# A change to a kernel

A Trainium2 kernel in Tile. Each change is traced through the code before it is run; then its result is given, and at the end why.

## The inputs

From the reference program:

~~~python
D_MODEL = 1024
BATCH = 1
SEQ = 256
DEPTH = 2
GRID_W = 64
CTX_LEN = 256
N_MIXERS = 2
N_A_LAYERS = (DEPTH + 1) // 2
N_B_LAYERS = DEPTH // 2
D_FF = 2816
N_MOD = 9
EPS = 1e-6
ROPE_BASE = 10000.0
Q_BLOCK = 128
NEG_INF = -1e30
A_HEADS = 8
A_HEAD_DIM = 64
A_V_DIM = 2 * A_HEAD_DIM
A_QKV_COLS = 3 * A_HEADS * A_V_DIM
A_WIDTH = A_HEADS * A_V_DIM
B_Q_HEADS = 16
B_KV_HEADS = 4
B_HEAD_DIM = 64
B_GROUP = B_Q_HEADS // B_KV_HEADS
B_QKV_COLS = (B_Q_HEADS + 2 * B_KV_HEADS) * B_HEAD_DIM
B_WIDTH = B_Q_HEADS * B_HEAD_DIM
WINDOW = 128
BAND_BLOCK = 128
N_BRANCH = 4
A_HEADS_2 = 4
A_HEAD_DIM_2 = 128
A_WIDTH_2 = A_HEADS_2 * A_HEAD_DIM_2
IDX_HEADS = 4
IDX_DIM = 64
TOPK_MAX = 256
CB_WIDTH = 512
CB_CONV = 31
CC_WIDTH = 512
CC_CONV = 3
SB_HEADS = 4
SB_HEAD_DIM = 128
SB_WIDTH = SB_HEADS * SB_HEAD_DIM
FFN_CONV = 3
ROPE_THETA = 500000.0
ROT_FRACTION_DIV = 4
BLOCK_Q = 128
NORM_EPS = 1e-6
N_IN = sum(SPLIT_SIZES)
_drawn_inputs = setup_inputs
def setup_inputs(seed=0):
    out = dict(first_inputs(seed))
    for name, value in second_inputs(seed + 1).items():
        if name != "x":
            out[name + "_2"] = value
    return out
def setup_inputs(seed=0):
    import zlib
    import numpy as np
    out = dict(_drawn_inputs(seed))
    spreads = {}
    factors = {'b_q_gain': 6.836,
     'b_k_gain': 6.495,
     'b_sink': 8.0,
     'g_qa_2': 7.305,
     'g_ka_2': 6.951,
     'g_kidx_2': 3.006,
     'cb_conv_b_2': 2.858,
     'cb_ln_b_2': 5.791}
    for name, (base, spread) in spreads.items():
        noise = np.random.default_rng([zlib.crc32(name.encode()), seed]).standard_normal(out[name].shape)
        drawn = base * np.exp(spread * noise) if base else spread * noise
        out[name] = __import__('jax').numpy.asarray(drawn.astype(out[name].dtype))
    for name, factor in factors.items():
        out[name] = (out[name] * factor).astype(out[name].dtype)
    return out
~~~

## The kernel

This version passes the check below. Parts that the changes do not touch are left out, as marked.

~~~python
import math
from contextlib import ExitStack, contextmanager
import numpy as np
import concourse.bass as bass
import concourse.tile as tile
from concourse import mybir
from concourse._compat import with_exitstack
F32 = mybir.dt.float32
F32R = mybir.dt.float32r
I32 = mybir.dt.int32
AF = mybir.ActivationFunctionType
OP = mybir.AluOpType
AX = mybir.AxisListType
D = 1024
NC = 8
L = 256
DFF = 2816
NH = DFF // 128
EPS = 1e-6
NEG = -1e30
LAM_INIT = 0.8 - 0.6 * math.exp(-0.3 * 0)
W_IN_AQ, W_IN_AK, W_IN_AV = 0, 512, 1024
W_IN_IDX = 1536
W_IN_GA, W_IN_GB = 1860, 2372
W_IN_CB, W_IN_CC, W_IN_CX = 2884, 3396, 3908
W_IN_SQ, W_IN_SK, W_IN_SV = 4420, 4932, 5444
W_IN_GATE = 5956
ALL = [getattr(mybir.EngineType, e) for e in ("DVE", "Activation", "PE", "SP")]
# ... lines 29 to 33 left out
C_ID, C_COS, C_SIN, C_BAND, C_TRI, C_NEG, C_INV = 0, 128, 256, 384, 640, 768, 896
C_COLS = 896 + 24
# ... lines 36 to 52 left out
    t[:, C_NEG:C_NEG + 128] = -1.0
    for off, rot in ((0, 32), (16, 16)):
        h = rot // 2
        f = np.float32(500000.0) ** (-(np.arange(h, dtype=np.float32) * np.float32(2.0)) / np.float32(rot))
        t[:, C_INV + off:C_INV + off + h] = f.astype(np.float32)
    return t
class Act:
    def __init__(s, room, n, T):
        s.per = 1024 // T
        m = (n + s.per - 1) // s.per
        s.hi = [room((128, s.per, T), F32R) for _ in range(m)]
        s.lo = [room((128, s.per, T), F32R) for _ in range(m)]
    def pair(s, k, sl=slice(None)):
        i, j = divmod(k, s.per)
        return s.hi[i][:, j, sl], s.lo[i][:, j, sl]
class Net:
    def __init__(s, ctx, tc, A, out):
        s.tc, s.nc, s.A, s.out = tc, tc.nc, A, out
        s.n = 0
        pool = lambda name, bufs, **k: ctx.enter_context(tc.tile_pool(name=name, bufs=bufs, **k))
        s.cp = pool("const", 1)
        s.rp = pool("raw", 3)
        s.wp = pool("wparts", 4)
        s.hp = pool("h", 8)
        s.tp = pool("tmp", 4)
        s.sp = pool("small", 8)
        s.mp = pool("misc", 2)
        s.pp = pool("psum", 4, space=bass.MemoryType.PSUM)
        s.late = ExitStack()
        s.cls = "m"
        s.turns = True
        s.bg, s.seen, s.turn, s.every = [], [None, None], 0, 1
    @contextmanager
    def side(s, cls):
        was, s.cls = s.cls, cls
        yield
        s.cls = was
    @contextmanager
    def phase(s, big, tp=1, ts=1, tu=1, **more):
        with s.tc.tile_pool(name=s.nm("phase"), bufs=1) as s.ph:
            s.bufs = dict(big=big, tp=tp, ts=ts, tu=tu, **more)
            yield
            assert not s.bg or all(c == "m" for _, c in s.bg)
    def nm(s, p):
        s.n += 1
        return f"{p}{s.n}"
    def const(s, shape, dt=F32, name="c"):
        n = s.nm(name)
        return s.cp.tile(shape, dt, name=n, tag=n)
    def room(s, tag):
        return lambda shape, dt=F32: s.ph.tile(list(shape), dt, name=s.nm(tag), tag=tag, bufs=s.bufs[tag])
    def big(s, shape, dt=F32):
        return s.room("big")(shape, dt)
    def tmp(s, shape=(128, 512), dt=F32):
        if s.cls == "m":
            return s.tp.tile(list(shape), dt, name=s.nm("tmp"), tag="tm")
        return s.room("t" + s.cls)(shape, dt)
    def small(s, shape, dt=F32):
        return s.sp.tile(list(shape), dt, name=s.nm("sm"), tag="s" + s.cls, bufs=8)
    def ps(s, shape=(128, 512), cls=None):
        cls = cls or s.cls
        return s.pp.tile(list(shape), F32, name=s.nm("ps"), tag="p" + cls, bufs=dict(m=3, p=1, s=2, u=2)[cls])
    def hact(s, n, T):
        return Act(lambda shape, dt: s.hp.tile(list(shape), dt, name=s.nm("h"), tag="h"), n, T)
    def act(s, n, T):
        return Act(s.big, n, T)
    def beside(s, gen, cls="s"):
        s.bg.append((gen, cls))
        return gen
    @contextmanager
    def behind(s, *engines):
        left, found = set(engines), []
        for ins in reversed(s.nc.cur_bb.bb.instructions):
            if not left:
                break
            if ins.engine in left:
                left.remove(ins.engine)
                found.append(ins)
        with ExitStack() as stack:
            for ins in found:
                stack.enter_context(s.tc.issue_after(ins))
            yield
    def pinned(s, gen, *engines):
        while True:
            with s.behind(*engines):
                if next(gen, s) is s:
                    return
            yield
    def step(s, i=0):
        gen, cls = s.bg.pop(i)
        with s.side(cls):
            if next(gen, s) is not s:
                s.bg.insert(len(s.bg) if s.turns else i, (gen, cls))
    def pause(s):
        for _ in range(4):
            yield
    def pump(s):
        s.turn += 1
        for mine in (False, True):
            at = [i for i, (_, cls) in enumerate(s.bg) if (cls == "p") == mine]
            if at and not (mine and s.turn % s.every):
                s.step(at[0])
    def finish(s, gen, until=lambda: False):
        while not until():
            at = [i for i, (g, _) in enumerate(s.bg) if g is gen]
            if not at:
                return
            s.step(at[0])
    def raw(s, src):
        shape = list(src.shape)
        t = s.rp.tile(shape, F32, name=s.nm("raw"), tag="raw")
        s.nc.sync.dma_start(t, src)
        return t
    def wparts(s, view):
        shape = list(view.shape)
        hi = s.wp.tile(shape, F32R, name=s.nm("whi"), tag="whi")
        lo = s.wp.tile(shape, F32R, name=s.nm("wlo"), tag="wlo")
        s.nc.scalar.activation(hi, view, AF.Copy)
        s.nc.vector.tensor_tensor(lo, view, hi.bitcast(F32), OP.subtract)
        return hi, lo
    def mm3(s, o, a, b, first, last):
        mm = s.nc.tensor.matmul
        mm(o, a[0], b[0], start=first, stop=False)
        mm(o, a[0], b[1], start=False, stop=False)
        mm(o, a[1], b[0], start=False, stop=last)
    def split_sb(s, dst, src):
        hi, lo = dst
        s.nc.scalar.activation(hi, src, AF.Copy)
        s.nc.vector.tensor_tensor(lo, src, hi.bitcast(F32), OP.subtract)
    def weights(s, w, row0, K, col0, ncols):
        step, pstep = 2048 // K, 1024 // K
        for c0 in range(0, ncols, step):
            n = min(step, ncols - c0)
            raw = s.raw(w[row0:row0 + 128 * K, col0 + c0:col0 + c0 + n].rearrange("(k p) n -> p k n", p=128))
            for p0 in range(0, n, pstep):
                yield (c0 + p0,) + s.wparts(raw[:, :, p0:min(p0 + pstep, n)])
    def lin_t(s, w, row0, K, col0, ncols, x, T, cb):
        for c0, hi, lo in s.weights(w, row0, K, col0, ncols):
            for j in range(hi.shape[2] // 128):
                o = s.ps((128, T))
                js = slice(j * 128, (j + 1) * 128)
                for k in range(K):
                    s.mm3(o, (hi[:, k, js], lo[:, k, js]), x.pair(k), k == 0, k == K - 1)
                cb(c0 // 128 + j, o)
                s.pump()
    def lin_t_head(s, wg, gcol, wu, ucol, x, ready, on_g, on_u):
        come = (p for w, c in ((wg, gcol), (wu, ucol)) for p in s.weights(w, 0, NC, c, 256))
        parts, o = [next(come)], {}
        def run(i, st):
            if i == len(parts):
                parts.append(next(come))
            if i not in o:
                o[i] = s.ps((128, 2 * L))
            sl = slice(st * L, (st + 1) * L)
            _, hi, lo = parts[i]
            for k in range(NC):
                s.mm3(o[i][:, sl], (hi[:, k, :], lo[:, k, :]), x.pair(k, sl), k == 0, k == NC - 1)
            if not st:
                (on_u if i > 1 else on_g)(i % 2, o[i])
            s.pump()
        s.drain(ready[1])
# ... lines 214 to 217 left out
    def lin_split(s, w, row0, K, x, add, mid):
        parts = list(s.weights(w, row0, K, 0, D))
        pair = [lambda sl, a=a, k=k: a.pair(k, sl) for a, n in x for k in range(n)]
        gen = iter(())
        for st in (1, 0):
# ... lines 223 to 237 left out
    def drain(s, gen):
        for _ in gen:
            pass
    def lin_n(s, x, groups, *jobs, between=()):
        parts, outs = [], []
        for w, col0, ncols, _ in jobs:
            kk = 2048 // ncols if ncols in (256, 512) else 4
            kp = kk // 2
            views = []
            for k0 in range(0, NC, kk):
                raw = s.raw(w[128 * k0:128 * (k0 + kk), col0:col0 + ncols].rearrange("(k p) n -> p k n", p=128))
                for kq in range(0, kk, kp):
                    views.append((k0 + kq, raw[:, kq:kq + kp, :]))
            parts.append(views)
            outs.append({})
        def run(i, g, ti, k0, hi, lo):
            if g not in outs[i]:
                outs[i][g] = s.ps((128, len(groups[g]), jobs[i][2]))
            mm, o, t = s.nc.tensor.matmul, outs[i][g][:, ti, :], groups[g][ti]
            for j in range(hi.shape[1]):
                k = k0 + j
                a = x.pair(k, slice(t * 128, (t + 1) * 128))
                mm(o, a[0], hi[:, j, :], start=k == 0, stop=False)
                mm(o, a[0], lo[:, j, :], start=False, stop=False)
                mm(o, a[1], hi[:, j, :], start=False, stop=k == NC - 1)
        def done(i):
            with s.side("p"):
                jobs[i][3]([outs[i][g] for g in range(len(groups))])
            for g in groups:
                for _ in g:
                    s.pump()
        if all(len(g) == 1 for g in groups):
            for i in range(len(jobs)):
                for k0, v in parts[i]:
                    hi, lo = s.wparts(v)
                    for g in range(len(groups)):
                        run(i, g, 0, k0, hi, lo)
                done(i)
            return
        ready = [[(k0,) + s.wparts(v) for k0, v in p] for p in parts]
        for g in range(len(groups)):
            if g == 1:
                s.drain(between)
            for i in range(len(jobs)):
                for ti in range(len(groups[g])):
                    for part in ready[i]:
                        run(i, g, ti, *part)
                if g == len(groups) - 1:
                    done(i)
    def rsqrt(s, m, n):
        v = s.nc.vector
        y, a = s.small((128, n)), s.small((128, n))
        yi = y.bitcast(I32)
        v.tensor_scalar(yi, m.bitcast(I32), 1, None, op0=OP.logical_shift_right)
        v.tensor_scalar(yi, yi, -1.0, float(0x5F3759DF), op0=OP.mult, op1=OP.add)
        for _ in range(3):
            v.tensor_tensor(a, y, y, OP.mult)
            v.scalar_tensor_tensor(a, a, -0.5, m, op0=OP.mult, op1=OP.mult)
            v.scalar_tensor_tensor(y, a, 1.5, y, op0=OP.add, op1=OP.mult)
        return y
    def mean_eps(s, src, n, scale=1.0):
        m = s.small((128, n))
        s.nc.vector.tensor_scalar(m, src, scale, EPS, op0=OP.mult, op1=OP.add)
        return m
    def col_sums(s, src, w, more=None):
        o = s.ps((128, 2, 2), "s")
        for t in range(2):
            sl = slice(t * 128, (t + 1) * 128)
            s.nc.tensor.matmul(o[:, t, :], src[:, sl], w, start=True, stop=more is None)
            if more is not None:
                s.nc.tensor.matmul(o[:, t, :], more[:, sl], w, start=False, stop=True)
        return o[:, :, 0]
    def row_bcast(s, y):
        o = s.ps((128, L), "s")
        for t in range(2):
            s.nc.tensor.transpose(o[:, t * 128:(t + 1) * 128], y[:, t:t + 1].to_broadcast([128, 128]), s.ident)
        return o
    def square_sums(s, src, n, w):
        acc = s.mp.tile([128, L], F32, name=s.nm("acc"), tag="acc")
        for c in range(n - 1):
            q = acc if c == 0 else s.tmp((128, L))
            s.nc.scalar.activation(q, src(c), AF.Square)
            if c:
                s.nc.vector.tensor_tensor(acc, acc, q, OP.add)
        q = s.tmp((128, L))
        s.nc.scalar.activation(q, src(n - 1), AF.Square)
        return s.col_sums(acc, w, q)
    def watch(s, st):
        s.seen[st] = []
    def see(s, st, c):
        if s.seen[st] is None:
            return
        first = not s.seen[st]
        q = s.mp.tile([128, L], F32, name=s.nm("acc"), tag="acc") if first else s.tmp((128, L))
        s.nc.scalar.activation(q, s.X[st][:, c, :], AF.Square)
        if len(s.seen[st]) == 2:
            acc, last = s.seen[st]
            s.nc.vector.tensor_tensor(acc, acc, last, OP.add)
            s.seen[st].pop()
        s.seen[st].append(q)
    def x_rstd(s, st):
        if s.seen[st] is None:
            s.watch(st)
            for c in range(NC):
                s.see(st, c)
        sums = s.col_sums(s.seen[st][0], s.mean_d, s.seen[st][1])
        s.seen[st] = None
        return s.rsqrt(s.mean_eps(sums, 2), 2)
# ... lines 346 to 360 left out
    def norm_begun(s, *a):
        gen = s.norm_mod(*a)
        next(gen)
        return gen
    def norm_gain(s, g):
        v = s.nc.vector
        raw, h = s.hact(NC, L), s.hact(NC, L)
# ... lines 368 to 373 left out
        r = s.mp.tile([128, 2], F32, name=s.nm("rstd"), tag="rstd")
        v.tensor_copy(r, y)
        rp = s.row_bcast(y)
        rb = s.mp.tile([128, L], F32, name=s.nm("rb"), tag="rb")
        s.nc.scalar.activation(rb, rp, AF.Copy)
        def scaled():
            for c in range(NC):
                t = s.tmp((128, L))
                v.scalar_tensor_tensor(t, s.X[0][:, c, :], g[:, c:c + 1], rb, op0=OP.mult, op1=OP.mult)
                s.split_sb(h.pair(c), t)
                yield
        return raw, r, rb, h, s.beside(scaled(), "m")
    def add_gated(s, l, j):
        def add(m, o, st):
            s.mod_ready(l, j)
            x = s.X[st][:, m, :]
            s.nc.vector.scalar_tensor_tensor(x, o, s.mods[l][:, j * 8 + m, st:st + 1], x, op0=OP.mult, op1=OP.add)
            s.see(st, m)
        return add
    def by_stream(s, T, add):
        def cb(m, o):
            for st in range(T // L):
                add(m, o[:, st * L:(st + 1) * L], st)
        return cb
    def add_plain(s, m, o, scale=1.0):
        x = s.X[0][:, m, :]
        s.nc.vector.scalar_tensor_tensor(x, o, scale, x, op0=OP.mult, op1=OP.add)
        s.see(0, m)
    def ffn(s, first, h, more, T, wg, gcol, wu, ucol, wo, pre, mul, cb, tail=None):
        groups = [[0, 1]] + [list(range(a, a + 4)) for a in range(2, NH, 4)]
        last = None
        for g in groups:
            a = s.act(len(g), T)
            head = g[0] == 0
            x = first if head else h
            for c0 in range(0, len(g), 2):
                got = {}
                def on_g(j, o):
                    got[j] = pre(g[c0 + j], o, head)
                def on_u(j, o):
                    t = s.tmp((128, T))
                    mul(t, got[j], o, head)
                    s.split_sb(a.pair(c0 + j), t)
                if head and T > L:
                    s.lin_t_head(wg, gcol, wu, ucol, x, more, on_g, on_u)
                else:
                    s.lin_t(wg, 0, NC, gcol + 128 * g[c0], 256, x, T, on_g)
                    s.lin_t(wu, 0, NC, ucol + 128 * g[c0], 256, x, T, on_u)
            if head and more and T == L:
                s.finish(more)
            if last is not None:
                s.lin_t(wo, 128 * last[0][0], len(last[0]), 0, D, last[1], T, cb)
            last = g, a
        if tail is None:
            s.watch(0)
            s.lin_t(wo, 128 * last[0][0], len(last[0]), 0, D, last[1], T, cb)
        else:
            s.lin_split(wo, 128 * last[0][0], len(last[0]), [(last[1], len(last[0]))], *tail)
    def silu_t(s, c, o, head):
        t = s.tmp((128, o.shape[1]))
        s.nc.scalar.activation(t, o, AF.Silu)
        return t
    def mul_t(s, dst, g, u, head):
        s.nc.vector.tensor_tensor(dst, g, u, OP.mult)
    def ffn_mod(s, h, ready, T, l, j, wi, wo, after=None):
        add = s.add_gated(l, j + 2)
        nxt = tail = None
        if after:
            nxt = s.hact(NC, T)
            tail = add, lambda: s.norm_mod(nxt, 1, *after)
        with s.phase(big=8):
            s.ffn(h, h, ready, T, wi, 0, wi, DFF, wo, s.silu_t, s.mul_t, s.by_stream(T, add), tail)
        return nxt, after and s.norm_begun(nxt, 0, *after)
    def load_rows(s, items):
        total = sum(a.shape[0] for _, a in items)
        store = s.const((128, total), name="cols")
        at = 0
        for name, a in items:
            s.col[name] = store[:, at:at + a.shape[0]]
            at += a.shape[0]
        batches, cur, n = [], [], 0
        for name, a in items:
            r = 0
            while r < a.shape[0]:
                k = min(128 - n, a.shape[0] - r)
                cur.append((a[r:r + k], n, k))
                n += k
# ... lines 461 to 464 left out
        if n:
            batches.append((cur, n))
        at = 0
        for cur, n in batches:
            st = s.mp.tile([128, 128], F32, name=s.nm("rows"), tag="rows")
# ... lines 470 to 474 left out
            s.nc.tensor.transpose(o[:, :n], st[:n, :], s.ident[:n, :n])
            s.nc.vector.tensor_copy(store[:, at:at + n], o[:, :n])
            at += n
    def bcast_rows(s, name, ap, n, t=None):
        if t is None:
            t = s.const((128, n), name=name)
        s.nc.sync.dma_start(t, bass.AP(tensor=ap.tensor, offset=ap.offset, ap=[[0, 128], [1, n]]))
        return t
    def setup(s):
        nc, A, v = s.nc, s.A, s.nc.vector
        s.col, s.half, s.gain, s.rope = {}, {}, {}, {}
        s.K = s.const((128, C_COLS), name="K")
        nc.sync.dma_start(s.K[:, C_ID:C_COS], A["consts"][:, C_ID:C_COS])
        s.ident = s.K[:, C_ID:C_ID + 128]
        xp = s.late.enter_context(s.tc.tile_pool(name="xctx", bufs=1))
        s.X = [s.const((128, NC, L), name="X"), xp.tile([128, NC, L], F32, name="Xc")]
        s.mean_d = s.const((128, 2), name="md")
        v.memset(s.mean_d, 1.0 / D)
        s.mean_c = s.const((128, 2), name="mc")
        v.memset(s.mean_c, 1.0 / 512)
        r = lambda ap: ap.rearrange("(n p) -> n p", p=128)
        rows = s.load_rows([("c", A["c"].rearrange("o (n p) -> (o n) p", p=128)), ("c_ctx", r(A["c_ctx"]))])
        more = s.load_rows([("ada_b0", r(A["ada_b"][0])), ("subln", A["a_subln_gain"])])
        next(rows)
        next(more)
        for _ in rows:
            pass
        s.late_rows = more, s.load_rows([("ada_b1", r(A["ada_b"][1]))])
        s.csil = s.const((128, NC, 32), name="csil")
        v.memset(s.csil, 0.0)
        nc.scalar.activation(s.csil[:, :, 0], s.col["c"], AF.Silu)
        nc.scalar.activation(s.csil[:, :, 1], s.col["c_ctx"], AF.Silu)
        s.mods = [s.const((128, 72, 2), name=f"mod{l}") for l in range(2)]
        s.ada_gen, s.ada_at = [s.ada(0), s.ada(1, range(4))], [0, 0]
    def load_x(s):
        nc, A = s.nc, s.A
        for _ in range(2):
            next(s.ada_gen[0])
        tiles = []
        for st, name in ((1, "ctx"), (0, "x")):
            for t in range(2):
                raw = s.wp.tile([128, D], F32, name=s.nm("x"), tag="whi")
                nc.sync.dma_start(raw, A[name][0, 128 * t:128 * (t + 1)])
                tiles.append(raw)
        nc.sync.dma_start(s.K[:, C_COS:], A["consts"][:, C_COS:])
        for _ in s.late_rows[0]:
            pass
        for st, raw in ((1, tiles[:2]), (0, tiles[2:])):
            for c in range(0, NC, 2):
                o = s.ps((128, 2, 2, 128), "s")
                for cc in range(2):
                    for t in range(2):
                        nc.tensor.transpose(o[:, cc, t, :], raw[t][:, (c + cc) * 128:(c + cc + 1) * 128], s.ident)
                nc.vector.tensor_copy(s.X[st][:, c:c + 2, :], o.rearrange("p c t q -> p c (t q)"))
    def store_x(s):
        nc = s.nc
        ot = [s.rp.tile([128, D], F32, name=s.nm("raw"), tag="raw") for _ in range(2)]
        for c in range(0, NC, 4):
            for t in range(2):
                o = s.ps((128, 4, 128))
                for cc in range(4):
                    nc.tensor.transpose(o[:, cc, :], s.X[0][:, c + cc, t * 128:(t + 1) * 128], s.ident)
                nc.vector.tensor_copy(ot[t][:, c * 128:(c + 4) * 128], o.rearrange("p c q -> p (c q)"))
                nc.sync.dma_start(s.out[0, t * 128:(t + 1) * 128, c * 128:(c + 4) * 128],
                                  ot[t][:, c * 128:(c + 4) * 128])
    def ada(s, l, steps=range(5)):
        nc, w = s.nc, s.A["ada_w"][l]
        mod, bias = s.mods[l], s.col[f"ada_b{l}"]
        for G in steps:
            n = 2048 if G < 4 else 1024
            q = n // 4
            kk = 2048 // n
            o = s.ps((128, q))
            for k0 in range(0, NC, kk):
                raw = s.raw(w[128 * k0:128 * (k0 + kk), 2048 * G:2048 * G + n].rearrange("(k p) n -> p k n", p=128))
                for kj in range(kk):
                    k = k0 + kj
                    for j in range(4):
                        nc.tensor.matmul(o[32 * j:32 * j + 32, :], s.csil[:, k, :], raw[:, kj, j * q:(j + 1) * q],
                                         start=k == 0, stop=k == NC - 1)
                for _ in range(1 if l and G > 2 else 2 if G > 1 or l else 1):
                    yield
            t = s.tmp((128, q))
            nc.vector.tensor_copy(t, o)
            if G or l:
                yield
            nb = q // 128
            o2 = s.ps((128, nb, 128))
            for b in range(nb):
                nc.tensor.transpose(o2[:, b, :], t[:, b * 128:(b + 1) * 128], s.ident)
            nj = n // 128
            dst = mod[:, 16 * G:16 * G + nj, :].rearrange("p (j b) t -> p b j t", b=nb)
            b_ap = bias[:, 16 * G:16 * G + nj].rearrange("p (j b) -> p b j", b=nb)
            for st in range(2):
                nc.vector.tensor_tensor(dst[:, :, :, st], o2.rearrange("p b (j q) -> p b j q", q=32)[:, :, :, st],
                                        b_ap, OP.add)
            for jm in range(2 * G, min(2 * G + 2, 9)):
                mv = mod[:, 8 * jm:8 * jm + 8, :]
                if jm % 3 == 1:
                    nc.vector.tensor_scalar(mv, mv, 1.0, None, op0=OP.add)
                elif jm in (2, 8):
                    nc.vector.tensor_scalar(mv, mv, 0.5, None, op0=OP.mult)
            s.ada_at[l] = G + 1
            yield
    def mod_ready(s, l, j):
        while s.ada_at[l] <= j // 2:
            with s.side("m"):
                next(s.ada_gen[l])
    def head_tables(s):
        nc, A, v = s.nc, s.A, s.nc.vector
        cos = s.K[:, C_COS:C_COS + 128].rearrange("p (t d) -> p t d", t=2)
        sin = s.K[:, C_SIN:C_SIN + 128].rearrange("p (t d) -> p t d", t=2)
        for m in "ab":
            for x in "qk":
                key = m + x
                g = s.bcast_rows("g" + key, A[f"{m}_{x}_gain"], 64)
                if x == "q":
                    v.tensor_scalar(g, g, 64 ** -0.5, None, op0=OP.mult)
# ... lines 593 to 596 left out
                for t in range(2):
# ... lines 598 to 601 left out
                    v.tensor_tensor(d4[:, :, 1, :], s4[:, :, 1, :], g3[:, :, 0, :], OP.mult)
                s.rope[key] = (c, sn)
                s.gain[key] = g
                yield
        s.sink = s.bcast_rows("sink", A["b_sink"], 16)
        lv = s.bcast_rows("lam", A["a_lambda"], 256, s.mp.tile([128, 256], F32, name="lam", tag="rb"))
        pr = s.mp.tile([128, 2, 64], F32, name="lamp", tag="rows")
# ... lines 609 to 617 left out
    def head_norm(s, banks, nh, dh, r=None):
        v = s.nc.vector
        n = len(banks) * nh
        ss = s.small((128, n))
        for i, b in enumerate(banks):
            q = s.tmp((128, nh, dh))
            s.nc.scalar.activation(q, b, AF.Square)
            v.tensor_reduce(ss[:, i * nh:(i + 1) * nh], q, axis=AX.X, op=OP.add)
        if r is None:
            y = s.rsqrt(s.mean_eps(ss, n, 1.0 / dh), n)
        else:
            r2, m = s.small((128, len(banks))), s.small((128, n))
            v.scalar_tensor_tensor(r2, r, 1.0 / dh, r, op0=OP.mult, op1=OP.mult)
            for i in range(len(banks)):
                sl = slice(i * nh, (i + 1) * nh)
                v.tensor_scalar(m[:, sl], ss[:, sl], r2[:, i:i + 1], EPS, op0=OP.mult, op1=OP.add)
            y = s.rsqrt(m, n)
            for i in range(len(banks)):
                sl = slice(i * nh, (i + 1) * nh)
                v.tensor_scalar(y[:, sl], y[:, sl], r[:, i:i + 1], None, op0=OP.mult)
        return [y[:, i * nh:(i + 1) * nh] for i in range(len(banks))]
    def unload(s, bank):
        x = s.tmp((128, 2, 4, 64))
        s.nc.scalar.activation(x, bank.rearrange("p t (h d) -> p t h d", d=64), AF.Copy)
        return x
    def scale_heads(s, x, r):
        x = x.rearrange("p t h d -> p (t h) d")
        s.nc.vector.tensor_tensor(x, x, r[:, :, None].to_broadcast([128, 8, 64]), OP.mult)
    def rope_lat(s, x, key, out):
        v = s.nc.vector
        c, sn = s.rope[key]
        u = s.tmp((128, 2, 4, 64))
        for t in range(2):
# ... lines 651 to 657 left out
            v.tensor_tensor(out(t), u[:, t], x[:, t], OP.add)
    def gain_ctx(s, x, key, out):
        for t in range(2):
            s.nc.vector.tensor_tensor(out(t), x[:, t], s.gain[key][:, None, :].to_broadcast([128, 4, 64]), OP.mult)
    def mixer_a(s, h, ready, after):
        nc, A, v = s.nc, s.A, s.nc.vector
        w, wo = A["a_w_qkv"][0], A["a_w_o"][0]
        add = s.add_gated(0, 5)
        G = [[2, 3], [0, 1]]
        gens = []
        def done(pr):
            for gen in gens[pr][:2]:
                s.finish(gen)
            return gens[pr][2]
        def out(pr):
            oact = done(pr)
            s.lin_t(wo, 256 * pr, 2, 0, D, oact, 512, s.by_stream(512, add))
        for pr in range(4):
# ... lines 676 to 678 left out
            def qk(x):
                def cb(outs):
                    xs = [s.unload(o) for o in outs]
                    rs = s.head_norm([y.rearrange("p t h d -> p (t h) d") for y in xs], 8, 64)
                    for i, st in enumerate((1, 0)):
                        y = xs[i]
                        s.scale_heads(y, rs[i])
                        (s.gain_ctx if st else s.rope_lat)(y, "a" + x, lambda t: y[:, t])
                        o = s.ps((128, 2, 2, 128))
                        for hh in range(2):
# ... lines 689 to 693 left out
                        ov = o.rearrange("p h t q -> p h (t q)")
                        nc.scalar.activation((qt if x == "q" else kt)[:, :, sl], ov, AF.Copy)
                return cb
            def on_v(outs):
                for i, st in enumerate((1, 0)):
                    nc.scalar.activation(vt[:, 2 * st:2 * st + 2, :], outs[i], AF.Copy)
            jobs = [(w, 256 * pr, 256, qk("q")), (w, D + 256 * pr, 256, qk("k")), (w, 2 * D + 256 * pr, 256, on_v)]
            for some in (jobs[:2], jobs[2:]) if pr == 0 else [[job] for job in jobs]:
                s.lin_n(h, G, *some, between=ready)
            oact = Act(s.room("oa"), 2, 512)
            got = [[], []]
            gens.append([s.beside(s.attend_a(hh, qt, kt, vt, oact, got[hh]), "su"[hh]) for hh in range(2)] + [oact])
            if pr > 1:
                out(pr - 2)
        out(2)
        for gen, g in zip(gens[3], got):
            s.finish(gen, lambda: g)
        nxt = s.hact(NC, 512)
        def mid():
            gen = s.beside(s.norm_mod(nxt, 1, *after), "m")
            done(3)
            s.finish(gen)
            return iter(())
        s.lin_split(wo, 256 * 3, 2, [(gens[3][2], 2)], add, mid)
        return nxt, s.norm_begun(nxt, 0, *after)
    def attend_a(s, hh, qt, kt, vt, oact, got):
        nc, v = s.nc, s.nc.vector
        hi, lo = oact.pair(hh)
        for st, nk, kb in ((1, 256, L), (0, 512, 0)):
            os = s.room("o" + s.cls)((128, 2, 128))
            for qi in (2 * st, 2 * st + 1):
                mx, sm, f = s.small((128, 2)), s.small((128, 2)), s.small((128, 2))
                S = [s.ps() for _ in range(2)]
                if st:
                    pb = s.tmp((128, 2, 256))
                    P = [pb[:, c, :] for c in range(2)]
                else:
                    P = [s.tmp() for _ in range(2)]
                pt, po = S[0][:, 0:nk], S[1][:, 0:128]
                for c in range(2):
                    cs = slice(64 * c, 64 * c + 64)
                    S[c] = S[c][:, 0:nk]
                    nc.tensor.matmul(S[c], qt[cs, hh, qi * 128:(qi + 1) * 128], kt[cs, hh, kb:kb + nk],
                                     start=True, stop=True)
                for c in range(2):
                    v.tensor_reduce(mx[:, c:c + 1], S[c], axis=AX.X, op=OP.max, negate=True)
                for c in range(2):
                    nc.scalar.activation(P[c], S[c], AF.Exp, bias=mx[:, c:c + 1], accum_out=sm[:, c:c + 1])
# ... lines 742 to 745 left out
                for j in range(nk // 128):
                    nc.tensor.transpose(pt[:, j * 128:(j + 1) * 128], a[:, j * 128:(j + 1) * 128], s.ident)
                at = s.tmp((128, nk))
                nc.scalar.activation(at, pt, AF.Copy)
                for j in range(nk // 128):
                    nc.tensor.matmul(po, at[:, j * 128:(j + 1) * 128], vt[:, kb // 128 + j, hh * 128:(hh + 1) * 128],
                                     start=j == 0, stop=j == nk // 128 - 1)
                nc.scalar.activation(os[:, qi - 2 * st, :], po, AF.Copy, scale=f[:, 0:1])
# ... lines 754 to 767 left out
            yield
    def mixer_b(s, h, ready):
        nc, A, v = s.nc, s.A, s.nc.vector
        w, wo = A["b_w_qkv"][0], A["b_w_o"][0]
        G = [[2, 3], [0, 1]]
        kz = [[s.big((128, 2, 512)) for _ in range(2)] for _ in range(2)]
        for i in range(2):
            nc.gpsimd.memset(kz[0][i][64:128], 0.0)
            nc.gpsimd.memset(kz[1][i][0:64], 0.0)
        vt = s.big((128, 4, 256))
        def on_k(outs):
            xs = [s.unload(o) for o in outs]
            rs = s.head_norm([y.rearrange("p t h d -> p (t h) d") for y in xs], 8, 64)
            for i, st in enumerate((1, 0)):
                kd = [s.tmp((128, 4, 2, 64)) for _ in range(2)]
                s.scale_heads(xs[i], rs[i])
                (s.gain_ctx if st else s.rope_lat)(xs[i], "bk", lambda t: kd[t][:, :, 0, :])
                for t in range(2):
                    nc.scalar.activation(kd[t][:, :, 1, :], kd[t][:, :, 0, :], AF.Copy)
                    o = s.ps((128, 4, 128))
                    for g in range(4):
                        nc.tensor.transpose(o[:, g, :], kd[t][:, g].rearrange("p u d -> p (u d)"), s.ident)
                    sl = slice(st * L + t * 128, st * L + (t + 1) * 128)
                    for i2 in range(2):
                        nc.scalar.activation(kz[0][i2][0:64, :, sl], o[0:64, 2 * i2:2 * i2 + 2, :], AF.Copy)
                        nc.vector.tensor_copy(kz[1][i2][64:128, :, sl], o[64:128, 2 * i2:2 * i2 + 2, :])
        def on_v(outs):
            for i, st in enumerate((1, 0)):
                nc.scalar.activation(vt[:, 2 * st:2 * st + 2, :], outs[i], AF.Copy)
        s.lin_n(h, G, (w, D, 256, on_k), (w, D + 256, 256, on_v), between=ready)
        oact = s.act(8, L)
        gens = []
        for g in range(4):
            got = {}
            def on_q(outs):
                x = s.unload(outs[0])
                s.scale_heads(x, s.head_norm([x.rearrange("p t h d -> p (t h) d")], 8, 64)[0])
                s.rope_lat(x, "bq", lambda t: x[:, t])
                o = s.ps((128, 2, 2, 128))
                for cc in range(2):
                    for t in range(2):
                        nc.tensor.transpose(o[:, cc, t, :],
                                            x[:, t, 2 * cc:2 * cc + 2, :].rearrange("p h d -> p (h d)"), s.ident)
                qt = s.room("qt")((128, 2, 256))
                nc.scalar.activation(qt, o.rearrange("p c t q -> p c (t q)"), AF.Copy)
                got["q"] = qt
            for gen in gens[g - 2] if g > 1 else ():
                s.finish(gen)
            s.lin_n(h, [[0, 1]], (w, 256 * g, 256, on_q))
            gens.append([s.beside(s.attend_b(g, cc, got["q"], kz, vt, oact), "su"[cc]) for cc in range(2)])
        while s.bg:
            s.pump()
        s.watch(0)
        s.lin_t(wo, 0, NC, 0, D, oact, L, s.by_stream(L, s.add_gated(1, 5)))
    def attend_b(s, g, cc, qt, kz, vt, oact):
        nc, v = s.nc, s.nc.vector
        for hf in range(2):
            hd = 4 * g + 2 * cc + hf
            at = s.room("at")((128, 4, 256))
            banks = [s.ps() for _ in range(2)]
            for qi in range(2):
                sc = banks[qi]
                nc.tensor.matmul(sc, qt[:, cc, qi * 128:(qi + 1) * 128], kz[hf][g // 2][:, g % 2, :],
                                 start=True, stop=True)
                far = sc[:, 128 * (1 - qi):128 * (2 - qi)]
                v.tensor_tensor(far, far, s.K[:, C_BAND + 128 * qi:C_BAND + 128 * (qi + 1)], OP.add)
# ... lines 834 to 841 left out
                if hf:
                    nc.scalar.activation(p, p, AF.Copy, scale=sm[:, 1:2])
                else:
                    v.tensor_scalar(p, p, sm[:, 1:2], None, op0=OP.mult)
                for j in range(4):
                    nc.tensor.transpose(sc[:, j * 128:(j + 1) * 128], p[:, j * 128:(j + 1) * 128], s.ident)
                nc.scalar.activation(at[:, :, qi * 128:(qi + 1) * 128], sc.rearrange("p (j q) -> p j q", j=4), AF.Copy)
                yield
            hs = slice(64 * hf, 64 * hf + 64)
            po = banks[0][hs, 0:256]
            for j in range(4):
                nc.tensor.matmul(po, vt[:, j, g * 64:(g + 1) * 64], at[:, j, :], start=j == 0, stop=j == 3)
            hi, lo = oact.pair(2 * g + cc)
            s.split_sb((hi[hs], lo[hs]), po)
            yield
    def setup2(s):
        nc, A, v = s.nc, s.A, s.nc.vector
        r = lambda ap: ap.rearrange("(n p) -> n p", p=128)
        r2 = lambda ap: ap.rearrange("j (n p) -> (j n) p", p=128)
        for l in range(2):
            yield from s.load_rows([(f"{k}{l}", r(A[k + "_2"][l])) for k in
# ... lines 863 to 876 left out
    def conv_rooms(s):
        s.late.close()
        up = s.late.enter_context(s.tc.tile_pool(name="conv", bufs=1))
        s.U = up.tile([128, 4, 30 + L], F32, name="U")
        s.U2 = up.tile([128, 4, 2 + L], F32, name="U2")
        s.nc.gpsimd.memset(s.U[:, :, 0:30], 0.0)
        s.nc.gpsimd.memset(s.U2[:, :, 0:2], 0.0)
    def rope2_tables(s):
# ... lines 885 to 897 left out
        for ph in range(2):
# ... lines 899 to 914 left out
            if ph:
                v.tensor_scalar(r, r, HALF_PI_1, HALF_PI_2, op0=OP.add, op1=OP.add)
            v.tensor_scalar(r, r, 3.1415925, -3.1415925, op0=OP.min, op1=OP.max)
            nc.scalar.activation(r, r, AF.Sin)
            s.trig.append(r.rearrange("p (t n) -> p t n", t=2))
# ... lines 920 to 932 left out
    def dsa(s, l, x0, r):
        nc, v, w = s.nc, s.nc.vector, s.A["w_in_2"][l]
        G = [[0], [1]]
        got = {}
        def on_idx(outs):
            x = s.big((128, 2, 6, 64))
            wi = s.mp.tile([128, 2, 4], F32, name=s.nm("wi"), tag="wi")
# ... lines 940 to 980 left out
        def on_v(outs):
            vt = s.big((128, 2, 512))
            for t in range(2):
                nc.scalar.activation(vt[:, t, :], outs[t][:, 0, :], AF.Copy, scale=r[:, t:t + 1])
            got["v"] = vt
# ... lines 986 to 1065 left out
        def on_b(m, o):
            sg[m] = s.tmp((128, L))
            nc.scalar.activation(sg[m], o, AF.Tanh, scale=0.5)
        def on_a(m, o):
            v.scalar_tensor_tensor(s.U[:, m, 30:30 + L], sg[m], 1.0, o, op0=OP.add, op1=OP.mult)
# ... lines 1071 to 1110 left out
    def conv_c(s, l, h):
# ... lines 1112 to 1115 left out
        def on_c(m, o):
            gc[m] = s.tmp((128, L))
            nc.scalar.activation(gc[m], o, AF.Copy)
        def on_x(m, o):
            v.tensor_tensor(s.U2[:, m, 2:2 + L], o, gc[m], OP.mult)
            t = cv[m] = s.tmp((128, L))
            v.tensor_scalar(t, s.U2[:, m, 0:L], taps[:, m:m + 1], None, op0=OP.mult)
            for j in (1, 2):
                v.scalar_tensor_tensor(t, s.U2[:, m, j:j + L], taps[:, 4 * j + m:4 * j + m + 1], t,
                                       op0=OP.mult, op1=OP.add)
        def on_b(m, o):
            v.tensor_tensor(cv[m], o, cv[m], OP.mult)
            s.split_sb(oact.pair(m), cv[m])
        for half in range(2):
            for off, f in ((W_IN_CC, on_c), (W_IN_CX, on_x), (W_IN_CB, on_b)):
                s.lin_t(w, 0, NC, off + 256 * half, 256, h, L, lambda m, o: f(2 * half + m, o))
        return oact
    def stick(s, l, x0, r, h):
        nc, v, w = s.nc, s.nc.vector, s.A["w_in_2"][l]
        qs, ks = (s.hp.tile([128, 4, L], F32, name=s.nm("h"), tag="h") for _ in range(2))
        vs = s.big((128, 2, 512))
        def on_v(outs):
            for t in range(2):
                nc.scalar.activation(vs[:, t, :], outs[t][:, 0, :], AF.Copy, scale=r[:, t:t + 1])
        yield s.lin_n(x0, [[0], [1]], (w, W_IN_SV, 512, on_v))
        s.lin_t(w, 0, NC, W_IN_SQ, 512, h, L,
                lambda m, o: nc.scalar.activation(qs[:, m], o, AF.Copy, scale=128 ** -0.5))
        s.lin_t(w, 0, NC, W_IN_SK, 512, h, L, lambda m, o: nc.scalar.activation(ks[:, m], o, AF.Copy))
        got = {}
        gen = s.attend_stick(qs, ks, vs, got)
        yield s.beside(s.pinned(gen, mybir.EngineType.PE), "u"), got
    def attend_stick(s, qs, ks, vs, got):
        nc, v = s.nc, s.nc.vector
# ... lines 1149 to 1152 left out
        for hp in range(2):
            z, sp = {}, {}
            for hd in (2 * hp, 2 * hp + 1):
                o = z[hd] = s.ps((128, 384))
                mm(o[:, 0:256], ks[:, hd, 0:128], qs[:, hd, :], start=True, stop=False, skip_group_check=True)
                mm(o[:, 256:384], ks[:, hd, 128:256], qs[:, hd, 128:256], start=False, stop=False,
                   skip_group_check=True)
                sp[hd] = s.tmp((128, 384))
                nc.scalar.activation(sp[hd], o, AF.Abs)
# ... lines 1162 to 1172 left out
            for hd, o in z.items():
                p = sp[hd]
                mm(o[:, 0:256], tri, p[:, 0:256], start=False, stop=False, skip_group_check=True)
                mm(o[:, 128:256], neg, p[:, 256:384], start=False, stop=False, skip_group_check=True)
                mm(o[:, 256:384], tri, p[:, 256:384], start=False, stop=True, skip_group_check=True)
                nc.scalar.activation(p, o, AF.Exp)
                av = p.rearrange("p (b q) -> p b q", b=3)[:, 0::2, :]
                nc.gpsimd.affine_select(out=av, in_=av, **diag)
            yield from s.pause()
            for hd, o in z.items():
                a, po = sp[hd], o[:, 0:256]
                mm(po, vs[:, 0, hd * 128:(hd + 1) * 128], a[:, 0:256], start=True, stop=False, skip_group_check=True)
                mm(po[:, 128:256], vs[:, 1, hd * 128:(hd + 1) * 128], a[:, 256:384], start=False, stop=True,
                   skip_group_check=True)
                s.split_sb(oact.pair(hd), po)
            yield
    def branch(s, l, b, h, wo, gen, got, merged):
        nc, v, w = s.nc, s.nc.vector, s.A["w_in_2"][l]
        bias = s.half[f"b_gate{l}"]
        for half in range(2):
            sg = {}
            def on_g(m, o):
                sg[m] = s.tmp((128, L))
                i = 8 * b + 4 * half + m
                nc.scalar.activation(sg[m], o, AF.Tanh, scale=0.5, bias=bias[:, i:i + 1])
            def on_y(m, o):
                dst = merged[0][half][:, m, :]
                g = dst if b == 2 else sg[m]
                v.scalar_tensor_tensor(g, sg[m], 1.0, o, op0=OP.add, op1=OP.mult)
                if b == 2:
                    return
                v.tensor_tensor(dst, dst, sg[m], OP.add)
                if merged[1]:
                    s.split_sb(merged[1].pair(4 * half + m), dst)
# ... lines 1207 to 1209 left out
    def conv_pre(s, l, rb):
        nc, v = s.nc, s.nc.vector
        taps = s.col[f"ffn_conv_w{l}"]
        def pre(c, o, head):
            g = s.room("gp")((128, 2 + L))
            nc.gpsimd.memset(g[:, 0:2], 0.0)
            if head:
                v.tensor_tensor(g[:, 2:2 + L], o, rb, OP.mult)
            else:
                nc.scalar.activation(g[:, 2:2 + L], o, AF.Copy)
            t = s.tmp((128, L))
# ... lines 1221 to 1226 left out
        def mul(dst, g, u, head):
            v.tensor_tensor(dst, g, u, OP.mult)
            if head:
                v.tensor_tensor(dst, dst, rb, OP.mult)
        return pre, mul
    def layer2(s, l):
        A = s.A
        x0, r, _, h, more = s.norm_gain(s.col[f"g_mix{l}"])
        with s.phase(big=12, tp=2, ts=3, tu=3, msk=2, qi=2):
# ... lines 1236 to 1241 left out
            merged = [[s.hp.tile([128, 4, L], F32, name=s.nm("h"), tag="h") for _ in range(2)], None]
# ... lines 1243 to 1247 left out
            s.watch(0)
            s.lin_t(A["w_merge_2"][l], 0, NC, 0, D, merged[1], L, lambda m, o: s.add_plain(m, o, 0.5))
            x0, _, rb, h, more = s.norm_gain(s.col[f"g_ffn{l}"])
        with s.phase(big=8, gp=3):
            s.ffn(x0, h, more, L, A["w_ffn_gate_2"][l], 0, A["w_ffn_up_2"][l], 0, A["w_ffn_down_2"][l],
                  *s.conv_pre(l, rb), s.add_plain)
    def run(s):
        A = s.A
        s.setup()
        s.load_x()
        yield "x0"
        h = s.hact(NC, 512)
        for _ in range(3):
            next(s.ada_gen[0])
        ready = [s.norm_begun(h, st, 0, 0) for st in (0, 1)]
        s.mod_ready(0, 1)
        s.beside(s.ada_gen[0], "m")
        tables = s.beside(s.pinned(s.head_tables(), *ALL), "m")
        more = s.beside(s.pinned(s.late_rows[1], *ALL), "m")
        h, lat = s.ffn_mod(h, ready, 512, 0, 0, A["ffn_pre_wi"][0], A["ffn_pre_wo"][0], (0, 3))
        s.finish(more)
        s.finish(tables)
        s.finish(s.ada_gen[0])
        yield "pre0"
        s.beside(s.ada_gen[1], "m")
        with s.phase(big=6, tp=4, ts=3, tu=3, oa=4, os=2, ou=2):
            h, lat = s.mixer_a(h, lat, (0, 6))
        yield "mixa"
        h, lat = s.ffn_mod(h, (lat, ()), 512, 0, 6, A["ffn_post_wi"][0], A["ffn_post_wo"][0], (1, 0))
        yield "post0"
        more = s.beside(s.pinned(s.setup2(), *ALL), "m")
        h, lat = s.ffn_mod(h, (lat, ()), 512, 1, 0, A["ffn_pre_wi"][1], A["ffn_pre_wo"][1], (1, 3))
        s.finish(more)
        s.finish(s.ada_gen[1])
        yield "pre1"
        s.beside(s.ada(1, range(4, 5)), "m")
        with s.phase(big=9, tp=5, ts=2, tu=2, qt=2, at=3):
            s.mixer_b(h, lat)
        yield "mixb"
        h = s.hact(NC, L)
        s.drain(s.norm_mod(h, 0, 1, 6))
        s.ffn_mod(h, None, L, 1, 6, A["ffn_post_wi"][1], A["ffn_post_wo"][1])
        yield "post1"
        s.conv_rooms()
        s.turns = False
        s.layer2(0)
        yield "l20"
        s.layer2(1)
        yield "l21"
@with_exitstack
def tile_kernel(ctx: ExitStack, tc: tile.TileContext, A: dict, out: bass.AP):
    net = Net(ctx, tc, A, out)
    for _ in net.run():
        pass
    net.store_x()
    net.late.close()
_INS = ['x', 'c', 'ctx', 'c_ctx', 'ada_w', 'ada_b', 'ffn_pre_wi', 'ffn_pre_wo', 'ffn_post_wi', 'ffn_post_wo',
        'a_w_qkv', 'a_w_o', 'a_q_gain', 'a_k_gain', 'a_lambda', 'a_subln_gain', 'b_w_qkv', 'b_w_o', 'b_q_gain',
        'b_k_gain', 'b_sink', 'positions_2', 'g_mix_2', 'w_in_2', 'b_gate_2', 'g_qa_2', 'g_ka_2', 'g_kidx_2',
        'w_oa_2', 'cb_conv_w_2', 'cb_conv_b_2', 'cb_ln_g_2', 'cb_ln_b_2', 'w_ob_2', 'cc_conv_w_2', 'w_oc_2',
        'w_od_2', 'w_merge_2', 'g_ffn_2', 'w_ffn_gate_2', 'w_ffn_up_2', 'ffn_conv_w_2', 'w_ffn_down_2']
def kernel(**inputs):
    import concourse.bacc as _bacc
    from concourse.bass_utils import run_bass_kernel_spmd as _run
    nc = _bacc.Bacc("TRN2", target_bir_lowering=False, num_devices=1)
    arrays, A = {}, {}
    given = {name: np.ascontiguousarray(inputs[name]) for name in _INS}
    given["consts"] = shape_constants()
    for name, a in given.items():
        arrays[f"in_{name}_dram"] = a
        A[name] = nc.dram_tensor(f"in_{name}_dram", a.shape, mybir.dt.from_np(a.dtype), kind="ExternalInput").ap()
    out = nc.dram_tensor("out_0_dram", (1, L, D), F32, kind="ExternalOutput").ap()
# ... lines 1320 to 1324 left out
~~~

## The check

Each version is built for the chip and then run in the instruction-level simulator with its race detector on. The run must end, and the outputs must be finite and agree with the reference within bounds. A version can fail by a data race, a semaphore race, a deadlock, NaN or inf, wrong values, a read of memory that it has not written, or a refusal by the build. The simulator fills memory that was never written with NaN and refuses most reads of bytes that still belong to an earlier tile. Tile gives a tile its slot at its first write; tiles of one tag take their slots in the order in which the code first writes them, while other ready work may be reordered; a deadlock over slots is found when the kernel is built. The race detector takes semaphore waits and drains, with what follows from them, as order. Queue order serves between TensorE's matmuls and transposes, except in the row-tile case below; on another engine it does not order a compute instruction's write after an earlier compute instruction's read, whatever the distance. It also counts as data races, when nothing orders them, two engines on one PSUM bank and 32-partition quadrant, reads included; two matmuls from different row tiles of one tiling mode into one bank and quadrant; and two Pool instructions in which different Q7 cores both read or both write the same 16 partitions, the cores being counted from each operand's start partition. A wait on an engine's compute instruction covers its earlier compute instructions. Most reads of SBUF or PSUM bytes last written under another tensor's name are refused, padding included.

## Change 1, to the kernel above

~~~diff
--- before.py
+++ after.py
@@ -505,7 +505,7 @@
         nc.scalar.activation(s.csil[:, :, 0], s.col["c"], AF.Silu)
         nc.scalar.activation(s.csil[:, :, 1], s.col["c_ctx"], AF.Silu)
         s.mods = [s.const((128, 72, 2), name=f"mod{l}") for l in range(2)]
-        s.ada_gen, s.ada_at = [s.ada(0), s.ada(1, range(4))], [0, 0]
+        s.ada_gen, s.ada_at = [s.ada(0), s.ada(1, range(3))], [0, 0]
     def load_x(s):
         nc, A = s.nc, s.A
         for _ in range(2):
@@ -795,6 +795,7 @@
             for i, st in enumerate((1, 0)):
                 nc.scalar.activation(vt[:, 2 * st:2 * st + 2, :], outs[i], AF.Copy)
         s.lin_n(h, G, (w, D, 256, on_k), (w, D + 256, 256, on_v), between=ready)
+        s.beside(s.ada(1, range(3, 5)), "m")
         oact = s.act(8, L)
         gens = []
         for g in range(4):
@@ -1280,7 +1281,6 @@
         s.finish(more)
         s.finish(s.ada_gen[1])
         yield "pre1"
-        s.beside(s.ada(1, range(4, 5)), "m")
         with s.phase(big=9, tp=5, ts=2, tu=2, qt=2, at=3):
             s.mixer_b(h, lat)
         yield "mixb"
~~~

### Trace

1. Hunks in order.
 - `setup`: `s.ada(1, range(4))` becomes `range(3)`. The generator `s.ada_gen[1]` now covers G=0..2, which is `mods[1]` columns 0..47 (j 0..5).
 - `mixer_b`: `s.beside(s.ada(1, range(3, 5)), "m")` is added after the k/v `lin_n`. It touches tags `raw`, `pm`, `tm`, columns 48..71 of `mods[1]`, and `ada_at[1]`.
 - `run`: the registration of `s.ada(1, range(4, 5))` before `mixer_b` is removed.

2. Coverage. Step G writes `mod[:, 16 * G:16 * G + nj, :]` with nj=16 for G<4 and 8 for G=4. Each step's columns are counted here as j pairs, two per G.
 - G=0 gives j 0,1. G=2 gives j 4,5. G=3 gives j 6,7. G=4 gives j 8.
 - `range(3)` and `range(3, 5)` together write 72 columns once. The adjustment loop `range(2 * G, min(2 * G + 2, 9))` applies +1 to j=7 in G=3 and 0.5 to j=8 in G=4, also once.

3. Can `mod_ready` call `next` on the shorter `s.ada_gen[1]` after its end, which would raise StopIteration? The test is `while s.ada_at[l] <= j // 2`, and after G=2 `ada_at[1]` is 3.
 - The layer-1 pre block uses j=2 through `add_gated(l, j + 2)`, and its next norm starts at (1, 3). `norm_mod` is left out; shift and scale at 3 and 4 give at most 4//2=2.
 - `add_gated(1, 5)` in `mixer_b` gives 5//2=2, and 3<=2 is false.
 - Index 6 and above is asked for only by `norm_mod(h, 0, 1, 6)` and `add_gated(1, 8)`, after `mixer_b`. The loop there stays false if `ada_at[1]` is 5 by that point, which step 4 checks.

4. Is the new generator surely finished? Its yields are 8+1+1=10 for G=3 and 4+1+1=6 for G=4, so it needs 17 calls.
 - Each q `lin_n` has `groups=[[0, 1]]`, hence two pumps.
 - Trip g=0: the list is [ada], and both pumps serve it (k=0, 1). Trip g=1: the list is [ada, s, u], so one pump goes to ada and one to an attend. Trips g=2 and g=3 finish the older attends first, and about one pump each reaches ada. About five calls are done, still inside G=3.
 - Then `while s.bg: s.pump()` runs until the list is empty, so the last call sets `s.ada_at[l] = G + 1` = 5. Both suspicions close here, before `s.watch(0)` and before any reader of j>=6.

5. PSUM slots. `pm` has 3 banks. Ada's `o` stays open across trips g=1..3.
 - The k/v `lin_n` is the tight one: (0,0), (1,0) and (0,1) are live together before `done(0)`. The new generator is registered after that call, so it holds nothing then.
 - Each q `lin_n` needs one `pm` bank, released when `unload` has read it; ada needs `o`, later `o2` after `o` is copied. The peak is two or three of three.
 - Could the long-lived `o` block a later q bank under strict rotation? Tile allocates from a free pool, so q tiles reuse the other two banks while `o` is held. No PE matmul of q needs ada's later copy.

6. `raw` has 3 slots of 8 KiB. Ada's [128, 1, 2048] fp32 is 8 KiB, and its four matmuls follow in the same step; a q `lin_n` takes one raw of 8×256×4 = 8 KiB and splits it into `whi`/`wlo` at once. No raw tile waits for a later step. `tm` is used by ada only for `t`, since `on_q` runs in side "p" and the attends in "s"/"u". No pool grows.

7. Inputs of the new steps. `s.csil` is written in `setup`; `s.col["ada_b1"]` by `late_rows[1]`, finished through `s.finish(more)` before "pre0". `s.mods[1]` is a const tile. `add_gated(1, 5)` reads columns 40..47 and the new writes start at 48.

8. Engine rules. Ada's matmuls have K=128 and 32-row outputs at 32j: column tiles, each in its own quadrant, so `start=k == 0` clears only its own bits, as the Trainium skill's PSUM page states for a zero region. They are full-height row tiles, so no row-tile clash arises. `o` shares no bank with q or attend tiles.

9. Earlier phases. `s.finish(s.ada_gen[1])` now ends after G=2 or returns at once if already popped. The `phase` assertion allows "m" entries. Interior lines of `attend_b` and `setup2` are left out; neither hunk alters them.

10. Weighing: no fault was found. The riskiest new access is the read of `mods[1]` j=6..8 after `mixer_b`; it is closed by `while s.bg: s.pump()`. The second risk, the bank held across q trips, is closed by the free-pool allocation. The forecast is a pass.

Verdict before the run: it passes the check (chance of passing: 93 in 100).

### Result

The version deadlocked.

~~~text
DeadlockException: Deadlock detected!
Tile whi2292_13950 (needed by I-13952, InstActivation from kernel.py::170) is waiting for a slot of tag 'whi' of pool 'wparts' (bufs=4); all of that tag's slots are held by whi2274_13816, whi2278_13848, whi2283_13882, whi2287_13915.
Tile raw2338_14213 (needed by I-14214, InstDMACopy from kernel.py::164) is waiting for a slot of tag 'raw' of pool 'raw' (bufs=3); all of that tag's slots are held by raw2291_13948, raw2300_14016, raw2329_14149.
Tile ps2197_13415 (needed by I-13496, InstMatmult from kernel.py::831) is waiting for a slot of tag 'pu' of pool 'psum' (bufs=2); all of that tag's slots are held by ps2196_13414, ps2212_13477.
Tile ps2289_13919 (needed by I-13920, InstMatmult from kernel.py::175) is waiting for a slot of tag 'pm' of pool 'psum' (bufs=3); all of that tag's slots are held by ps2276_13820, ps2280_13852, ps2285_13886.
If the tiles on a line above must be live at the same time, raise bufs= for their tag or give some of them another tag.
  line 1320, in kernel: with tile.TileContext(nc) as tc:
~~~

## Why change 1 failed

Another version passed the same check. Against the failing version:

~~~diff
--- before.py
+++ after.py
@@ -80,7 +80,7 @@
         s.pp = pool("psum", 4, space=bass.MemoryType.PSUM)
         s.late = ExitStack()
         s.cls = "m"
-        s.turns = True
+        s.turns, s.went = True, {}
         s.bg, s.seen, s.turn, s.every = [], [None, None], 0, 1
     @contextmanager
     def side(s, cls):
@@ -142,16 +142,21 @@
         gen, cls = s.bg.pop(i)
         with s.side(cls):
             if next(gen, s) is not s:
-                s.bg.insert(len(s.bg) if s.turns else i, (gen, cls))
+                s.bg.insert(i, (gen, cls))
     def pause(s):
         for _ in range(4):
             yield
     def pump(s):
         s.turn += 1
         for mine in (False, True):
-            at = [i for i, (_, cls) in enumerate(s.bg) if (cls == "p") == mine]
-            if at and not (mine and s.turn % s.every):
-                s.step(at[0])
+            first = {}
+            for i, (_, cls) in enumerate(s.bg):
+                if (cls == "p") == mine:
+                    first.setdefault(cls if s.turns else mine, i)
+            if first and not (mine and s.turn % s.every):
+                cls = min(first, key=lambda c: s.went.get(c, 0))
+                s.went[cls] = s.turn
+                s.step(first[cls])
     def finish(s, gen, until=lambda: False):
         while not until():
             at = [i for i, (g, _) in enumerate(s.bg) if g is gen]
@@ -552,7 +557,7 @@
                     for j in range(4):
                         nc.tensor.matmul(o[32 * j:32 * j + 32, :], s.csil[:, k, :], raw[:, kj, j * q:(j + 1) * q],
                                          start=k == 0, stop=k == NC - 1)
-                for _ in range(1 if l and G > 2 else 2 if G > 1 or l else 1):
+                for _ in range(2 if l and G >= 3 else 4 if l else 2 if G > 1 else 1):
                     yield
             t = s.tmp((128, q))
             nc.vector.tensor_copy(t, o)
~~~

Each `attend_b` takes `banks = [s.ps() for _ in range(2)]` from its class, which has two slots. `banks[0]` is written at qi=0 and stays held until `po = banks[0][hs, 0:256]` is read; `banks[1]` is first written one `yield` later. Two same-class generators that have both done only qi=0 therefore hold both slots, and neither gets its second.

In `step`, `s.bg.insert(len(s.bg) if s.turns else i, (gen, cls))` rotates the list. With ada in it, the two pumps of trips g=1, 2 and 3 go to ada and an `s` generator. The list then is [u2, ada, s2, s3, u3]. `while s.bg` steps u2 (qi=0), ada, s2 (qi=1), s3, u3 (qi=0), then u2 needs `banks[1]`. The message agrees: ps2197 waits while ps2196 (its sibling by number) and ps2212 hold `pu`. The `whi`, `raw` and `pm` lines are likely consequences, the output projection waiting for `oact`.

Previously ada's 7 calls fitted into the k/v `lin_n`'s 8 pumps, so s2 and u2 each got a step before s3 and u3.

The repair's `s.bg.insert(i, (gen, cls))` and per-class `first.setdefault` let only the oldest generator of a class advance. That cures it. The rule is in the code's bank lifetimes and the message.

On a chip. The build stops while the instructions are being ordered, so no program exists and nothing reaches a chip.

The trace in hindsight. Step 4 found that with [ada, s, u] "one pump goes to ada and one to an attend", but assumed only the total number of calls mattered. It ended at "until the list is empty" without running that loop. Carrying the order through `len(s.bg) if s.turns else i` and the two `yield`s of `attend_b` against `dict(m=3, p=1, s=2, u=2)` would have shown u2 and u3 each at qi=0.

Step 5 counted only `pm`, and step 8 only noted that banks are not shared; no step visited `pu`. Step 10 ranked risks without it.

A smaller slip in step 4: `ada_at` becomes 5 on the 16th call, not on the last; the 17th only ends the generator. The count of 17 calls, the five calls in the trips, the coverage of columns and the 8 KiB raw sizes hold on recount.

To carry over. When a background generator is added to a rotating list, replay the list's order through the drain loop and count the slots of every class whose generators keep a tile across a `yield`, not only the class of the newcomer.
